# A change to a kernel

A Trainium2 kernel in Tile. Each change is traced through the code before it is run; then its result is given, and at the end why.

## The inputs

From the reference program:

~~~python
D_MODEL = 1024
BATCH = 1
SEQ = 256
DEPTH = 2
N_META = 16
BLOCK = 128
PAD = BLOCK - N_META
ROPE_THETA = 10000.0
NORM_EPS = 1e-6
MASK_VALUE = -1e30
MLA_HEADS = 8
MLA_Q_LORA = 256
MLA_KV_LORA = 128
MLA_NOPE = 64
MLA_ROPE = 32
MLA_V = 64
MLA_QK = MLA_NOPE + MLA_ROPE
SB_HEADS = 8
SB_HEAD_DIM = 64
DIFF_HEADS = 4
DIFF_HEAD_DIM = 64
DIFF_V_DIM = 2 * DIFF_HEAD_DIM
N_BRANCHES = 3
MLA_OUT = MLA_HEADS * MLA_V
SB_OUT = SB_HEADS * SB_HEAD_DIM
DIFF_QK = DIFF_HEADS * 2 * DIFF_HEAD_DIM
DIFF_OUT = DIFF_HEADS * DIFF_V_DIM
BRANCH_WIDTH = MLA_OUT + SB_OUT + DIFF_OUT
D_FF = 4 * D_MODEL
IN_SIZES = (MLA_Q_LORA, MLA_KV_LORA, MLA_ROPE,
            SB_OUT, SB_OUT, SB_OUT,
            DIFF_QK, DIFF_QK, DIFF_OUT,
            N_BRANCHES * D_MODEL)
IN_COLS = sum(IN_SIZES)
MOBA_HEAD_DIM = 128
MOBA_HEADS = D_MODEL // (2 * MOBA_HEAD_DIM)
MOBA_BLOCK = 256
MOBA_TOPK = 3
MOBA_QBLOCK = 32
GLA_DV = 128
GLA_HEADS = D_MODEL // (2 * GLA_DV)
GLA_DK = GLA_DV // 2
def setup_inputs(seed=0):
    out = dict(first_inputs(seed))
    for name, value in second_inputs(seed + 1).items():
        if name != "x":
            out[name + "_2"] = value
    return out
def setup_inputs(seed=0):
    import zlib
    import numpy as np
    out = dict(_drawn_inputs(seed))
    spreads = {}
    factors = {'mla_cq_norm_g': 8.0,
     'mla_ckv_norm_g': 6.136,
     'mla_q_norm_g': 8.0,
     'mla_k_norm_g': 7.693,
     'diff_q_norm_g': 3.447,
     'diff_k_norm_g': 3.57,
     'diff_out_norm_g': 3.11,
     'gate_b': 6.011,
     'rpe_bias_2': 10.772,
     'ev_gk_b_2': 8.0,
     'ev_norm_2': 27.923,
     'od_a_log_2': 3.989,
     'od_norm_2': 34.313}
    for name, (base, spread) in spreads.items():
        noise = np.random.default_rng([zlib.crc32(name.encode()), seed]).standard_normal(out[name].shape)
        drawn = base * np.exp(spread * noise) if base else spread * noise
        out[name] = __import__('jax').numpy.asarray(drawn.astype(out[name].dtype))
    for name, factor in factors.items():
        out[name] = (out[name] * factor).astype(out[name].dtype)
    return out
~~~

## The kernel

This version passes the check below. Parts that the changes do not touch are left out, as marked.

~~~python
import math
from contextlib import ExitStack
from itertools import chain, cycle
import numpy as np
import concourse.bass as bass
import concourse.tile as tile
from concourse import mybir
F32 = mybir.dt.float32
F32R = mybir.dt.float32r
BF16 = mybir.dt.bfloat16
I32 = mybir.dt.int32
AF = mybir.ActivationFunctionType
# ... lines 13 to 19 left out
KD = 8
# ... lines 21 to 27 left out
NF = 4
# ... lines 29 to 80 left out
    on = np.zeros((128, 240), f)
# ... lines 82 to 114 left out
    same = k // 64 == j // 64
# ... lines 116 to 140 left out
    same = k // 64 == j // 64
# ... lines 142 to 188 left out
def layout2(f, o):
# ... lines 190 to 205 left out
    o["small2"] = np.concatenate([d[n] for n, _ in SMALL2], 1)
# ... lines 207 to 274 left out
SM_W = sum(n for _, n in SM_NAMES)
class Prog:
# ... lines 277 to 286 left out
    def act(self, out, src, func, **k):
        i = self.nc.scalar.activation(out, src, func, **k).ins
        if func in TABLED and not self.tc.in_control_flow:
            if self.cur_set:
                self.after(i, self.cur_set)
            self.in_set.append(i)
# ... lines 293 to 365 left out
    def setup(self, ctx):
# ... lines 367 to 373 left out
        t = self.p_res.tile([128, sum(n for _, n in SMALL2)], F32, name="sm2")
# ... lines 375 to 378 left out
    def pools1(self, ctx):
# ... lines 380 to 407 left out
        for l in range(2):
# ... lines 409 to 412 left out
            self.sm.append(d)
# ... lines 414 to 434 left out
    def transpose_v(self, src, heads, dv, groups):
# ... lines 436 to 445 left out
        n = heads // groups * NM
        for c in range(4):
            g = c * groups // 4
# ... lines 449 to 460 left out
    def block1(self, l):
# ... lines 462 to 507 left out
        tiles = [(0, 128), (128, 128)] + ([] if last else [(256, 16)])
# ... lines 509 to 652 left out
        def pv(P, v, g, hg, dv):
# ... lines 654 to 656 left out
            x0 = self.p_P.tile([128, 4, 256], F32, name="pt0")
# ... lines 658 to 663 left out
            for i in range(hg // 2):
# ... lines 665 to 667 left out
                self.act(x0[:, i * 2:i * 2 + 2].rearrange("p a b -> p (a b)"), ps, AF.Copy)
# ... lines 669 to 675 left out
            for ch in range(2 * g, 2 * g + 2):
                o = self.ps_a.tile([128, 512], F32, name="a")[:, :N]
                for h in range(hg * g, hg * g + hg):
# ... lines 679 to 683 left out
                    self.mm(o[r:r + dv, 0:256], vt[:, 1, cs], x0[:, h - hg * g], False, False)
# ... lines 685 to 861 left out
        for f0, fn in ((0, 12), (12, 12), (24, 8)):
            fh = one.tile([128, 12, T], F32R, name="fh", tag="outh")
            fl = one.tile([128, 12, T], F32R, name="fl", tag="outl")
            for m in range(fn):
# ... lines 866 to 873 left out
                next(ada, None)
            for m in range(8):
# ... lines 876 to 884 left out
                next(ada, None)
# ... lines 886 to 996 left out
    def mixer_out(self, l, w, oh, ol):
# ... lines 998 to 1008 left out
        for m in range(2):
# ... lines 1010 to 1012 left out
            head.append((ps, wt))
# ... lines 1014 to 1030 left out
        of = self.p_tmp3.tile([128, T], F32, name="of", tag="f")[:, :S]
        nc.vector.scalar_tensor_tensor(of, o, w, rs, op0=MUL, op1=MUL)
        nc.vector.tensor_tensor(of, of, gate, op=MUL)
        self.split(oh, ol, of)
    def mixer_even(self, l):
        nc, ap, c, sm = self.nc, self.ap, self.c2, self.sm2
        with ExitStack() as ctx:
# ... lines 1038 to 1131 left out
            for t in range(2):
# ... lines 1133 to 1139 left out
                at.append(a)
# ... lines 1141 to 1197 left out
    def mixer_odd(self, l):
        nc, ap, c, sm, mb = self.nc, self.ap, self.c2, self.sm2, self.mb2
        v = nc.vector
        with ExitStack() as ctx:
# ... lines 1202 to 1257 left out
            R = [til("R%d" % t, [128, 8, 64]) for t in range(2)]
            for t in range(2):
                nc.gpsimd.memset(R[t], 0.0)
                for i in range(2):
                    B8 = [8, 8, 64]
                    v.scalar_tensor_tensor(R[t][32 * i:32 * i + 8], rows[:, None, t * 128 + 64 * i:t * 128 + 64 * i + 64].to_broadcast(B8),
# ... lines 1264 to 1280 left out
            def inverse(t):
# ... lines 1282 to 1284 left out
                self.mm(ps, co["half"], f2(R[t]))
# ... lines 1286 to 1327 left out
            for g in both:
                next(g)
# ... lines 1330 to 1398 left out
            for i in range(7):
                for g in both:
                    next(g)
                    next(fill)
                if i in (2, 4):
                    next(fill)
# ... lines 1405 to 1423 left out
            for t in range(2):
                pc = [A(), A()]
                for h in range(8):
                    self.mm64([(pc[i][:, hs(h)], kbg[r, t, h], X8[r, t, h]) for i, (_, r) in enumerate(hc[:2])])
# ... lines 1428 to 1463 left out
            for g, hs4 in quad:
# ... lines 1465 to 1471 left out
                if g == 0:
                    next(fill)
# ... lines 1474 to 1478 left out
                next(fill)
            pst = [A() for _ in range(4)]
            for g, hs4 in quad:
                for j, h in hs4:
                    self.mm64([(pst[2 * g + i][:, cs(j, 128)], kend[r, 0, h], wv[r, 0, h]) for i, (_, r) in enumerate(hc[:2])],
                              start=j == 0, stop=False)
                v.tensor_copy(f2(st[0][:, 4 * g:4 * g + 4]), pst[2 * g])
            for i in range(1, 3):
# ... lines 1487 to 1496 left out
                next(fill)
            norms = [[norm(t, g) for g in range(2)] for t in range(2)]
            for t in range(2):
                ch = [(i, *rows(2 * t + i)[1:], slice(t * 128 + 64 * i, t * 128 + 64 * i + 64)) for i in range(2)]
                for g, hs4 in quad:
# ... lines 1502 to 1518 left out
                    next(norms[t][g])
                    if t + g < 2:
                        next(fill)
                    if t == 0 and g == 0:
                        next(norms[0][0])
                    elif t and g == 0:
                        self.act_set(LNEXP)
                        (n00, n01), (n10, n11) = norms
                        for n in (n01, n00, n01):
                            next(n)
            for n in (n00, n10, n10, n10, n01, n11, n11, n11):
                next(n)
            self.mixer_out(l, ap["od_out"], oh, ol)
    def moe(self, l):
        nc, ap, c, sm = self.nc, self.ap, self.c2, self.sm2
        ident, m = c["ident"], self.modT[l]
        with ExitStack() as ctx:
            P = lambda *a, **k: self.pool(ctx, *a, **k)
            one, p_d, p_h, p_x, p_o, p_r = P("mone", 1), P("dd", 2), P("hh", 2), P("xg", 2), P("acc", 1), P("rt", 1)
            self.p_ew = P("ew", 1)
            self.slots = chain((NW - 3, NW - 2, *range(6), NW - 1, *range(6, NW - 3)), cycle(range(NW)))
# ... lines 1540 to 1546 left out
            shared = self.eload([ap["sh"][l]], (0, 1))[0]
            ahead = [self.eload([ap["moe"][l, j] for j in range(2)])]
            shared += self.eload([ap["sh"][l]], (2,))[0]
            ahead += [self.eload([ap["moe"][l, e + j] for j in range(2)]) for e in range(2, NF, 2)]
# ... lines 1551 to 1553 left out
            h2 = p_x.tile([128, KD, S], F32, name="xg")
# ... lines 1555 to 1560 left out
            R = {}
            route = self.route(l, self.lg, p_r, A, R)
            next(route)
# ... lines 1564 to 1575 left out
            def up(j):
# ... lines 1577 to 1582 left out
                s.append(p_h.tile([128, S], F32, name="sd%d" % j, bufs=1))
# ... lines 1584 to 1594 left out
            self.experts(l, R, route, acc, hNh, hNl, ahead, (p_x, p_d, p_h, p_y, ps_u, ps_b, ps_y, ps_c), up, down)
# ... lines 1596 to 1604 left out
    def eload(self, srcs, parts=(0, 1, 2)):
        ws = [[] for _ in srcs]
        for i in parts:
            for w, src in zip(ws, srcs):
                t = self.p_ew.tile([128, 2048], F32, name="ew", tag="ew%d" % next(self.slots))
                self.last_load = self.nc.sync.dma_start(out=t, in_=src[:, 2048 * i:2048 * i + 2048]).ins
                w.append(t)
        return ws
    def route(self, l, lg, p, A, R):
# ... lines 1614 to 1672 left out
        R.update(pp=pp, ppb=ppb, WT=WT)
# ... lines 1674 to 1691 left out
        pps, ids = til("pps", [128, 2, 64]), til("ids", [1, 64], I32)
        v.tensor_copy(f2(pps), ps[:, 0:128])
        v.tensor_copy(ids, ps[:1, 128:192])
        R.update(pps=pps, Rm=Rm, Rb=Rb, ids=ids)
# ... lines 1696 to 1732 left out
        R.update(ppx=ppx, ppxT=ppxT, WTx=WTx, idx=idx)
        yield
    def experts(self, l, R, route, acc, hNh, hNl, ahead, pools, up, down):
# ... lines 1736 to 1738 left out
        def dynamic(ids, r):
            with ExitStack() as c1:
                if self.last_load and not self.tc.in_control_flow:
                    c1.enter_context(self.tc.issue_after(self.last_load))
                e = nc.sync.value_load(ids[0:1, r:r + 1], min_val=0, max_val=63)
            return ap["moe"][l, bass.ds(e, 1)].rearrange("a p c -> p (a c)")
        def gather(col, cap, xg=None):
            n = col.shape[2]
            w = n * cap
            Dm = p_d.tile([128, 2, 256], F32R, name="D")[:, :, :w].rearrange("p t (n s) -> p t n s", n=n)
            B = [128, 2, n, cap]
            nc.vector.tensor_tensor(Dm, c["iota1"][:, None, None, :cap].to_broadcast(B), col[:, :, :, None].to_broadcast(B),
                                    op=ALU.is_equal)
            xg = xg or p_x.tile([128, KD, 256], F32, name="xg")
            for g in range(4):
                ps = ps_c.tile([128, 512], F32, name="o")
                for i in range(2):
                    k = 2 * g + i
                    for t in range(2):
                        for part in (hNh, hNl):
                            self.mm(ps[:, i * w:(i + 1) * w], part[:, t, k * 128:(k + 1) * 128],
                                    Dm[:, t].rearrange("p a b -> p (a b)"), t == 0 and part is hNh, t == 1 and part is hNl)
                dst = xg[:, 2 * g:2 * g + 2, :w]
                src = ps[:, :2 * w].rearrange("p (a b) -> p a b", a=2)
                if g % 2:
                    nc.vector.tensor_copy(dst, src)
                else:
                    self.act(dst, src, AF.Copy)
            return xg
        def block(xg, x0, ws, sel, places, weights, last=None):
            n = len(ws)
            m = 128 // n
            bc = ps_b.tile([128, 512], F32, name="b")
            for j, (sp, sw) in enumerate(sel):
                o = slice(m * j, m * j + m)
                B = [sp.shape[0], m]
                self.mm(bc[o, 0:S], sp.to_broadcast(B), places)
                self.mm(bc[o, S:2 * S], sw.to_broadcast(B), weights)
            C = p_h.tile([128, S], F32R, name="C")
            nc.vector.tensor_scalar(C, bc[:, 0:S], c["iotap%d" % n], None, op0=ALU.is_equal)
            wj = p_h.tile([128, S], F32, name="wj")
            rw = p_h.tile([128, 1], F32, name="rw")
            nc.vector.scalar_tensor_tensor(wj, C.bitcast(F32), 1.0, bc[:, S:2 * S], op0=MUL, op1=MUL, accum_out=rw)
            u = ps_u.tile([128, 512], F32, name="u")
            for k in range(KD):
                for j in range(n):
                    self.mm(u[m * j:m * j + m], xg[:, k, x0 + m * j:x0 + m * j + m],
                            ws[j][k // 4][:, (k % 4) * 512:(k % 4 + 1) * 512], k == 0, k == KD - 1)
            s = p_h.tile([128, 256], F32, name="s")
            self.act(s, u[:, 0:256], AF.Silu)
            nc.vector.scalar_tensor_tensor(s, s, rw, u[:, 256:512], op0=MUL, op1=MUL)
            if last:
                last(0)
            tp = ps_b.tile([128, 512], F32, name="b")[:, :256]
            for k in range(2):
                nc.tensor.transpose(tp[:, k * 128:(k + 1) * 128], s[:, k * 128:(k + 1) * 128], ident)
            hT = p_h.tile([128, 2, 128], F32, name="hT")
            self.act(hT.rearrange("p a b -> p (a b)"), tp, AF.Copy)
            if last:
                last(1)
            yy = []
            for q in range(2):
                yh = p_y.tile([128, 512], F32R, name="yh%d" % q)
                yl = p_y.tile([128, 512], F32R, name="yl%d" % q)
                yy.append((yh, yl))
                y = ps_y.tile([128, 512], F32, name="y")
                for k in range(2):
                    for j in range(n):
                        o = k * 1024 + q * 512
                        self.mm(y[m * j:m * j + m], hT[:, k, m * j:m * j + m], ws[j][2][:, o:o + 512], k == 0, k == 1)
                self.split(yh, yl, y)
            def finish(half):
                for q in (2 * half, 2 * half + 1):
                    o = ps_c.tile([128, 512], F32, name="o")
                    yh, yl = yy[half]
                    for i in range(2):
                        cs = slice((2 * q + i) % 4 * 128, ((2 * q + i) % 4 + 1) * 128)
                        self.mm(o[:, i * S:(i + 1) * S], yh[:, cs], C, True, False)
                        self.mm(o[:, i * S:(i + 1) * S], yl[:, cs], C, False, True)
                    self.combine(acc, q, o)
            return finish
        b, p, q = NF, NF + NB, NF + NB + NP
        two = [[(r, r + 1), (r + 2, r + 3)] for r in range(p, q, 4)]
        four = [[tuple(range(r, r + 4)), tuple(range(r + 4, r + 8))] for r in range(q, 64, 8)]
        groups = [[(r, r + 1), (r + 2, r + 3)] for r in range(0, NF, 4)]
        groups += [four[0], [(b,), (b + 1,)], four[1], [(b + 2,), (b + 3,)], four[2], two[0], two[1], four[3], two[2], four[4], two[3]]
        first = (self.identb2[:64], ident[:64])
        pair = lambda a, i: [tuple(x[:, r:r + 1] for x in (first if r < NF else (R["Rb"], R["Rm"]))) for r in a[i]]
        gathered = lambda g: gather(R["pp" if g[0][0] < NF else "pps"][:, :, g[0][0]:g[-1][-1] + 1], 128 // len(g[0]))
        def more(x0, xg):
            if x0 < NX:
                with self.tc.If(total > x0):
                    gather(R["ppx"][:, :, x0:x0 + 2], 64, xg)
                    ws = self.eload([dynamic(R["idx"], x0 + j) for j in range(2)])
                    end = block(xg, 0, ws, [(ident[:NX, x0 + j:x0 + j + 1],) * 2 for j in range(2)], R["ppxT"], R["WTx"])
                    for half in range(2):
                        end(half)
                    more(x0 + 2, xg)
        xs, last, n = [gathered(groups[0])], None, 0
        for i, g in enumerate(groups):
            for j, u in enumerate(g):
                ws = ahead.pop(0) if ahead else self.eload([dynamic(R["ids"], r) for r in u])
                if n in (0, 4):
                    next(route)
                def between(half, i=i, j=j, n=n, end=last):
                    if end:
                        end(half)
                    if n == 0 and half == 0:
                        up(1)
                    if n == 2:
                        down(half)
                    if half and j and i + 1 < len(groups):
                        xs.append(gathered(groups[i + 1]))
                last = block(xs[i], 128 * j, ws, pair(g, j), R["ppb"], R["WT"], between)
                n += 1
            if i == MORE:
                for half in range(2):
# ... lines 1856 to 1861 stand in the diff
            last(half)
    def run(self):
        nc, ap = self.nc, self.ap
        with ExitStack() as ctx:
            self.setup(ctx)
            self.xT = self.p_res.tile([128, KD, T], F32, name="xT")
            self.x = self.xT[:, :, :S]
            ph = self.dbg.get("phases", "1aemom")
            self.rot = "1" in ph
            if "1" in ph:
                with ExitStack() as c1:
                    self.pools1(c1)
                    for l in range(2):
                        self.block1(l)
            else:
                nc.sync.dma_start(out=self.x, in_=ap["xin"])
            with ExitStack() as c2:
                self.p_c2 = self.pool(c2, "c2", 1)
                self.c2 = self.load_consts(self.p_c2, "cst2", CONST2)
                with ExitStack() as c3:
                    self.mb2 = self.load_masks(self.p_c2, self.pool(c3, "mtmp", 1), "masks2", MASKS2)
                self.identb2 = self.mb2["ident"]
                self.rw = self.p_c2.tile([128, 2, KD, 64], F32, name="rw")
                for l in range(2):
                    nc.scalar.dma_start(out=self.rw[:, l], in_=ap["router"][l])
                if "e" in ph:
                    self.mixer_even(0)
                    self.dump("dbg_mix0")
                if "m" in ph:
                    self.moe(0)
                    self.dump("dbg_moe0")
                if "o" in ph:
                    self.mixer_odd(1)
                    self.dump("dbg_mix1")
                if "n" in ph or ph.count("m") > 1:
                    self.moe(1)
                self.store("out", 2, nc.sync)
_OUT = ("out", (128, 8, 256))
def kernel(**inputs):
    import concourse.bacc as bacc
    from concourse.bass_utils import run_bass_kernel_spmd
    arrays = prep(inputs)
    nc = bacc.Bacc("TRN2", target_bir_lowering=False, num_devices=1)
    ap = {n: nc.dram_tensor(n, a.shape, mybir.dt.from_np(a.dtype), kind="ExternalInput").ap() for n, a in arrays.items()}
    ap["out"] = nc.dram_tensor("out", _OUT[1], F32, kind="ExternalOutput").ap()
    with tile.TileContext(nc) as tc:
        Prog(tc, ap).run()
    r = run_bass_kernel_spmd(nc, [arrays], core_ids=[0])
    o = np.asarray(r.results[0]["out"])
    return np.ascontiguousarray(o.transpose(2, 1, 0).reshape(1, S, D))
~~~

## The check

Each version is built for the chip and then run in the instruction-level simulator with its race detector on. The run must end, and the outputs must be finite and agree with the reference within bounds. A version can fail by a data race, a semaphore race, a deadlock, NaN or inf, wrong values, a read of memory that it has not written, or a refusal by the build. The simulator fills memory that was never written with NaN and refuses most reads of bytes that still belong to an earlier tile. Tile gives a tile its slot at its first write; tiles of one tag take their slots in the order in which the code first writes them, while other ready work may be reordered; a deadlock over slots is found when the kernel is built.

## Change 1, to the kernel above

~~~diff
--- before.py
+++ after.py
@@ -1856,6 +1856,7 @@
                     last(half)
                 last = None
                 total = nc.values_load(R["idx"][0:1, NX:NX + 1], min_val=0, max_val=NX)
+                ahead.append(self.eload([dynamic(R["ids"], r) for r in groups[i + 1][0]]))
                 more(0, xs[i])
                 self.last_load = None
         for half in range(2):
~~~

### Trace

1. The diff has one hunk. After `total = nc.values_load(...)` and before `more(0, xs[i])`, it appends `self.eload([dynamic(R["ids"], r) for r in groups[i + 1][0]])` to `ahead`. It touches tags `ew0` to `ew(NW-1)` of the pool `P("ew", 1)`, the iterator `self.slots`, `self.last_load`, the sync queue, and the list `ahead`.

2. Does the right block consume the new entry? `ahead` starts with two entries: ranks 0 and 1, and, through `range(2, NF, 2)` with NF = 4, ranks 2 and 3. Trips n = 0 and n = 1 pop them, both in group 0. At i = MORE the list is empty, the new entry goes in, and the next trip (group MORE+1, j = 0) pops it. Its `u` is `groups[MORE+1][0]`, the same ranks. The j = 1 trip finds the list empty and loads itself. Pairing is correct.

3. Are the operands defined? `R["ids"]` is filled by `v.tensor_copy(ids, ps[:1, 128:192])`, and unchanged loads for groups 1 onward read it the same way. The shape `[1, 64]` covers every rank. `dynamic` runs outside control flow, so `issue_after(self.last_load)` applies to a load also outside it. The addresses are the ones group MORE+1 would have used.

4. Group sizes: five `four` groups and four `two` groups are listed. Hence q = 24, p = 8, NB = 4 and NP = 16. The next group's first unit holds n = 1, 2 or 4 experts, depending on MORE (its definition is left out). The prefetch therefore holds 3, 6 or 12 tiles of 2048 × 4 = 8192 bytes per partition, three per expert.

5. How many slots exist? The definition of NW is left out. The chain draws NW-3, NW-2, six, NW-1, then `range(6, NW - 3)`. The initial loads draw 2 + 6 + 1 + 6 = 15 tiles, which fits NW = 15 exactly: 120 KiB. A much larger NW is implausible: visible residents include `xg` at 2 × 8 KiB, `hNh` and `hNl`, `acc`, `xT` and the y splits, against about 208 KiB usable per the Trainium skill's SBUF page.

6. Lifetimes of the prefetched tiles: they are written before `more` and last read by `self.mm(... ws[j][k // 4] ...)` and `ws[j][2]` in group MORE+1, after all of `more` has closed. With bufs = 1, no later tile of those tags can take the slot until those matmuls are placed.

7. What does `more` draw? Each level runs `self.eload` on two experts: six tiles. The Python recursion builds every level with `x0 < NX`, whatever `total` is at run time, so NX/2 levels draw 3·NX tiles in tag order following the prefetch. Let the prefetch start at slot s, with NW = 15. For n = 1 it holds s..s+2, level 0 takes s+3..s+8, level 1 takes s+9..s+14, and level 2 starts at s again. For n = 2 it holds s..s+5, level 0 takes s+6..s+11, and level 1 takes s+12..s+14 and then s. For n = 4 only three tags remain, so level 0 already wraps.

8. Can the held slot be freed in time? Outside control flow the scheduler could delay the DMA until the readers are placed. Here the DMA is inside `with self.tc.If(total > x0)`, a unit whose contents do not interleave with outside work. The matmuls that free slot s follow the If. The first write inside needs slot s; slot s needs the later matmuls; those follow the If. That is a cycle over slots.

9. Did the earlier order have it? Before, nothing from `ahead` was live over `more`. Each level's tiles were read by its own `block` before the next level's `eload`, so wrapping was harmless. The change alone carries live `ew` tiles across.

10. Does NX reach the wrap? Its value is left out. A wrap needs NX of at least 6, 4 or 2 for n = 1, 2 or 4. The overflow table serves capacities of 64 (ranks 0 to 3), 128, 64 and 32 over 256 tokens; one expert of ranks 0 to 3 chosen by every token already overflows by three blocks of 64, and two such experts need six. A recursion built for this purpose plausibly has NX of 6 or more.

11. Remaining places: `xs[i+1]` was already gathered before `more`, so `xg` slots are unchanged. `self.last_load = None` still follows `more`. No PSUM bank is touched.

12. Weighing: data, addresses and pairing are sound. The fault is the single-buffered `ew` tags held across nested Ifs that cycle through all of them. The forecast is a slot deadlock found at build, subject to the unseen NW, NX and MORE.

Verdict before the run: it deadlocks (chance of passing: 14 in 100).

### Result

The version deadlocked.

~~~text
DeadlockException: Deadlock detected!
Tile ew_16970 (needed by I-16751, BassTileConditionalBlock from kernel.py::1830) is waiting for a slot of tag 'ew13' of pool 'ew' (bufs=1); all of that tag's slots are held by ew_16739.
If the tiles on a line above must be live at the same time, raise bufs= for their tag or give some of them another tag.
  line 1908, in kernel: with tile.TileContext(nc) as tc:
~~~

## Trying a fix

Step 8 found this fault. The message's `ew_16739` is likely a prefetched tile on `ew13`; `ew_16970` belongs to the waiting conditional block `I-16751`. The repair must keep the prefetch's tags out of `more`'s rotation; extra tags would need unproven space.

~~~diff
--- before.py
+++ after.py
@@ -1857,6 +1857,10 @@
                 last = None
                 total = nc.values_load(R["idx"][0:1, NX:NX + 1], min_val=0, max_val=NX)
+                held = [next(self.slots) for _ in range(3 * len(groups[i + 1][0]))]
+                self.slots = iter(held)
                 ahead.append(self.eload([dynamic(R["ids"], r) for r in groups[i + 1][0]]))
+                self.slots = cycle([t for t in range(NW) if t not in held])
                 more(0, xs[i])
+                self.slots = cycle(chain(range(held[-1] + 1, NW), range(held[-1] + 1)))
                 self.last_load = None
         for half in range(2):
~~~

The prefetch draws exactly three tags per expert, and `more` then cycles only through the others, so the conditional waits for no later reader. No space is added. The risk is earlier reuse inside the nested blocks: six held tags leave about eight or nine for six-tile levels. Each level's readers precede the next level's loads, and tag `o` already needs such reuse. An unseen small remainder or another slot cycle is less likely. Chance of passing: 84 in 100.

The patched version passed the check.

The run confirms that keeping the prefetched tags out of `more`'s draws cures the deadlock, and that the levels can live on the tags left; it was not run on a chip. The prefetch stays whole. Given up is room: the levels rotate over fewer tags, so a load may wait for an earlier reader. "Six held tags" and "about eight or nine" left are guesses at the unseen NW and MORE, which the pass does not settle.

## Why change 1 failed

With one slot per tag, a tile whose readers have to follow a conditional block, and cannot be reordered ahead of it, must not hold a tag that the block, nested levels included, has to draw. This comes from `P("ew", 1)`, from the block being scheduled as one unit and from the message. Before the change no `ew` tile with later readers was live across `more`, and each level's own tiles were read before the next level's loads.

On a chip. The build stops while the instructions are being ordered, so no program exists and nothing reaches a chip.

The trace in hindsight. Steps 7 and 8 decided it and hold: six tags per level, wrapping onto tiles whose readers follow the `If`. The counts recompute: 2 + 6 + 1 + 6 = 15 initial tiles, and with NW = 15 a wrap at level 2, 1 or 0 for one, two or four experts. Step 5's NW = 15 and step 10's NX of 6 or more were guesses about left-out values. The failing run shows that the recursion wraps onto a held tag and that `ew13` exists; the patched version's pass agrees. The exact NW, NX and MORE, and which level met the tag, stay open. The runs showed no second fault.

To carry over. When a load is hoisted above conditional blocks, list every later draw on its tags inside those blocks, counting all nested levels as built. A bufs=1 tile whose readers have to follow the block, and cannot be reordered ahead of it, must not share a tag with any of them.
